# PLE gate projection moved to a seven-product Strassen–Winograd scheme, with the FFN emitting Winograd operands for it

A Trainium2 kernel in Tile, reviewed for correctness before it was run.

## The reference

~~~python
import jax, jax.numpy as jnp
from jax import lax
import numpy as np
D_MODEL = 1024
BATCH = 1
SEQ = 512
DEPTH = 2
N_MIXERS = 2
MLA_HEADS = 8
MLA_Q_LORA = 256
MLA_KV_LORA = 256
MLA_NOPE = 128
MLA_ROPE = 64
MLA_V = 128
ROPE_THETA = 10000.0
Q_BLOCK = 128
HGRN_HEADS = 8
HGRN_DK = D_MODEL // HGRN_HEADS
HGRN_DV = D_MODEL // HGRN_HEADS
HGRN_CHUNK = 64
D_FF = ((8 * D_MODEL // 3 + 255) // 256) * 256
D_PLE = 256
LN_EPS = 1e-5
RMS_EPS = 1e-6
DEEPNORM_ALPHA = (2 * DEPTH) ** 0.25
DEEPNORM_BETA = (8 * DEPTH) ** -0.25
N_MLA_LAYERS = (DEPTH + N_MIXERS - 1) // N_MIXERS
N_HGRN_LAYERS = DEPTH // N_MIXERS
kernel_name = 'hybrid_mla_hgrn2_deepnorm_ple'
def layer_norm(x, g, b):
    xf = x.astype(jnp.float32)
    mu = jnp.mean(xf, axis=-1, keepdims=True)
    var = jnp.mean(jnp.square(xf - mu), axis=-1, keepdims=True)
    y = (xf - mu) * lax.rsqrt(var + LN_EPS) * g.astype(jnp.float32) + b.astype(jnp.float32)
    return y.astype(x.dtype)
def rms_norm(x, g):
    xf = x.astype(jnp.float32)
    y = xf * lax.rsqrt(jnp.mean(jnp.square(xf), axis=-1, keepdims=True) + RMS_EPS) * g.astype(jnp.float32)
    return y.astype(x.dtype)
def rope_tables(positions):
    inv_freq = ROPE_THETA ** (-jnp.arange(0, MLA_ROPE, 2, dtype=jnp.float32) / MLA_ROPE)
    ang = positions.astype(jnp.float32)[..., None] * inv_freq
    return jnp.cos(ang), jnp.sin(ang)
def apply_rope(t, cos, sin):
    half = t.shape[-1] // 2
    t1, t2 = t[..., :half], t[..., half:]
    out = jnp.concatenate([t1 * cos - t2 * sin, t2 * cos + t1 * sin], axis=-1)
    return out.astype(t.dtype)
def mla_mixer(x, cos, sin, w_dqkv, q_norm, kv_norm, w_uq, w_ukv, w_o):
    B, S, _ = x.shape
    H = MLA_HEADS
    down = x @ w_dqkv
    c_q = rms_norm(down[..., :MLA_Q_LORA], q_norm)
    c_kv = rms_norm(down[..., MLA_Q_LORA:MLA_Q_LORA + MLA_KV_LORA], kv_norm)
    k_rope = apply_rope(down[..., MLA_Q_LORA + MLA_KV_LORA:], cos, sin)
    q = (c_q @ w_uq).reshape(B, S, H, MLA_NOPE + MLA_ROPE)
    q_nope = q[..., :MLA_NOPE]
    q_rope = apply_rope(q[..., MLA_NOPE:], cos[:, :, None, :], sin[:, :, None, :])
    kv = (c_kv @ w_ukv).reshape(B, S, H, MLA_NOPE + MLA_V)
    k_nope, v = kv[..., :MLA_NOPE], kv[..., MLA_NOPE:]
    nblk = S // Q_BLOCK
    scale = (MLA_NOPE + MLA_ROPE) ** -0.5
    kpos = jnp.arange(S, dtype=jnp.int32)
    qpos = kpos.reshape(nblk, Q_BLOCK)
    def to_blocks(t):
        return jnp.moveaxis(t.reshape((B, nblk, Q_BLOCK) + t.shape[2:]), 1, 0)
    def attend(blk):
        qn, qr, qp = blk
        s = (jnp.einsum('bqhd,bkhd->bhqk', qn, k_nope)
             + jnp.einsum('bqhr,bkr->bhqk', qr, k_rope)).astype(jnp.float32) * scale
        s = jnp.where(kpos[None, None, None, :] <= qp[None, None, :, None], s, -jnp.inf)
        w = jax.nn.softmax(s, axis=-1).astype(v.dtype)
        return jnp.einsum('bhqk,bkhd->bqhd', w, v)
    o = lax.map(attend, (to_blocks(q_nope), to_blocks(q_rope), qpos))
    o = jnp.moveaxis(o, 0, 1).reshape(B, S, H * MLA_V)
    return o @ w_o
def hgrn2_mixer(x, lb, w_in, out_norm, w_o):
    B, S, _ = x.shape
    H, DK, DV, C = HGRN_HEADS, HGRN_DK, HGRN_DV, HGRN_CHUNK
    proj = x @ w_in
    q = jax.nn.silu(proj[..., :H * DK].astype(jnp.float32)).reshape(B, S, H, DK)
    f = proj[..., H * DK:2 * H * DK].astype(jnp.float32).reshape(B, S, H, DK)
    v = proj[..., 2 * H * DK:2 * H * DK + H * DV].astype(jnp.float32).reshape(B, S, H, DV)
    gate = proj[..., 2 * H * DK + H * DV:]
    lb = lb.reshape(H, DK)
    log_f = jnp.logaddexp(jnp.log(lb), jnp.log1p(-lb) + jax.nn.log_sigmoid(f))
    k = (1.0 - lb) * jax.nn.sigmoid(-f)
    n = S // C
    def to_chunks(t):
        return t.reshape(B, n, C, H, t.shape[-1]).transpose(1, 0, 3, 2, 4)
    causal = jnp.tril(jnp.ones((C, C), dtype=bool))
    def step(state, chunk):
        qc, kc, gc, vc = chunk
        G = jnp.cumsum(gc, axis=2)
        inter = jnp.einsum('bhtd,bhde->bhte', qc * jnp.exp(G), state)
        diff = G[:, :, :, None, :] - G[:, :, None, :, :]
        decay = jnp.exp(jnp.where(causal[:, :, None], diff, -jnp.inf))
        A = jnp.einsum('bhtd,bhsd,bhtsd->bhts', qc, kc, decay)
        intra = jnp.einsum('bhts,bhse->bhte', A, vc)
        G_last = G[:, :, -1:, :]
        new_state = (jnp.exp(G_last[:, :, 0, :])[..., None] * state
                     + jnp.einsum('bhsd,bhse->bhde', kc * jnp.exp(G_last - G), vc))
        return new_state, inter + intra
    s0 = jnp.zeros((B, H, DK, DV), jnp.float32)
    _, o = lax.scan(step, s0, (to_chunks(q), to_chunks(k), to_chunks(log_f), to_chunks(v)))
    o = o.transpose(1, 0, 3, 2, 4).reshape(B, S, H, DV)
    o = rms_norm(o, out_norm.reshape(H, DV))
    o = o * jax.nn.silu(gate.astype(jnp.float32)).reshape(B, S, H, DV)
    return o.reshape(B, S, H * DV).astype(x.dtype) @ w_o
def swiglu_ffn(x, w_in, w_down):
    h = x @ w_in
    g, u = h[..., :D_FF], h[..., D_FF:]
    return (jax.nn.silu(g) * u) @ w_down
def setup_inputs(seed: int = 0) -> dict:
    key = jax.random.key(seed)
    ks = jax.random.split(key, 24)
    def w(k, shape, fan_in, scale=1.0):
        return jax.random.normal(k, shape, jnp.float32) * (fan_in ** -0.5) * scale
    def gain(k, shape):
        return 1.0 + 0.05 * jax.random.normal(k, shape, jnp.float32)
    def bias(k, shape):
        return 0.02 * jax.random.normal(k, shape, jnp.float32)
    NM, NH = N_MLA_LAYERS, N_HGRN_LAYERS
    return {
        'x': jax.random.normal(ks[0], (BATCH, SEQ, D_MODEL), jnp.float32),
        'p': jax.random.normal(ks[1], (DEPTH, BATCH, SEQ, D_PLE), jnp.float32),
        'positions': jnp.tile(jnp.arange(SEQ, dtype=jnp.int32)[None, :], (BATCH, 1)),
        'mla_w_dqkv': w(ks[2], (NM, D_MODEL, MLA_Q_LORA + MLA_KV_LORA + MLA_ROPE), D_MODEL),
        'mla_q_norm': gain(ks[3], (NM, MLA_Q_LORA)),
        'mla_kv_norm': gain(ks[4], (NM, MLA_KV_LORA)),
        'mla_w_uq': w(ks[5], (NM, MLA_Q_LORA, MLA_HEADS * (MLA_NOPE + MLA_ROPE)), MLA_Q_LORA),
        'mla_w_ukv': w(ks[6], (NM, MLA_KV_LORA, MLA_HEADS * (MLA_NOPE + MLA_V)), MLA_KV_LORA),
        'mla_w_o': w(ks[7], (NM, MLA_HEADS * MLA_V, D_MODEL), MLA_HEADS * MLA_V, DEEPNORM_BETA),
        'hgrn_w_in': w(ks[8], (NH, D_MODEL, 2 * HGRN_HEADS * HGRN_DK + 2 * HGRN_HEADS * HGRN_DV), D_MODEL),
        'hgrn_lb_logits': 0.1 * jax.random.normal(ks[9], (DEPTH, HGRN_HEADS * HGRN_DK), jnp.float32),
        'hgrn_out_norm': gain(ks[10], (NH, HGRN_HEADS * HGRN_DV)),
        'hgrn_w_o': w(ks[11], (NH, HGRN_HEADS * HGRN_DV, D_MODEL), HGRN_HEADS * HGRN_DV, DEEPNORM_BETA),
        'ffn_w_in': w(ks[12], (DEPTH, D_MODEL, 2 * D_FF), D_MODEL),
        'ffn_w_down': w(ks[13], (DEPTH, D_FF, D_MODEL), D_FF, DEEPNORM_BETA),
        'ln_mix_g': gain(ks[14], (DEPTH, D_MODEL)),
        'ln_mix_b': bias(ks[15], (DEPTH, D_MODEL)),
        'ln_ffn_g': gain(ks[16], (DEPTH, D_MODEL)),
        'ln_ffn_b': bias(ks[17], (DEPTH, D_MODEL)),
        'ple_w_proj': w(ks[18], (DEPTH, D_PLE, D_MODEL), D_PLE),
        'ple_w_gate': w(ks[19], (DEPTH, D_MODEL, D_MODEL), D_MODEL),
    }
def reference(x, p, positions, mla_w_dqkv, mla_q_norm, mla_kv_norm, mla_w_uq, mla_w_ukv, mla_w_o,
              hgrn_w_in, hgrn_lb_logits, hgrn_out_norm, hgrn_w_o, ffn_w_in, ffn_w_down,
              ln_mix_g, ln_mix_b, ln_ffn_g, ln_ffn_b, ple_w_proj, ple_w_gate):
    cos, sin = rope_tables(positions)
    lb_soft = jax.nn.softmax(hgrn_lb_logits.astype(jnp.float32), axis=0)
    lower_bounds = jnp.cumsum(lb_soft, axis=0) - lb_soft[0:1]
    for i in range(DEPTH):
        j = i // N_MIXERS
        if i % N_MIXERS == 0:
            h = mla_mixer(x, cos, sin, mla_w_dqkv[j], mla_q_norm[j], mla_kv_norm[j],
                          mla_w_uq[j], mla_w_ukv[j], mla_w_o[j])
        else:
            h = hgrn2_mixer(x, lower_bounds[i], hgrn_w_in[j], hgrn_out_norm[j], hgrn_w_o[j])
        x = layer_norm(DEEPNORM_ALPHA * x + h, ln_mix_g[i], ln_mix_b[i])
        x = layer_norm(DEEPNORM_ALPHA * x + swiglu_ffn(x, ffn_w_in[i], ffn_w_down[i]), ln_ffn_g[i], ln_ffn_b[i])
        x = x + jax.nn.sigmoid(x @ ple_w_gate[i]) * (p[i] @ ple_w_proj[i])
    return x
_drawn_inputs = setup_inputs
def setup_inputs(seed=0):
    import zlib
    import numpy as np
    out = dict(_drawn_inputs(seed))
    spreads = {}
    factors = {'mla_q_norm': 8.0, 'mla_kv_norm': 8.0, 'hgrn_lb_logits': 8.0, 'hgrn_out_norm': 6.011}
    for name, (base, spread) in spreads.items():
        noise = np.random.default_rng([zlib.crc32(name.encode()), seed]).standard_normal(out[name].shape)
        drawn = base * np.exp(spread * noise) if base else spread * noise
        out[name] = __import__('jax').numpy.asarray(drawn.astype(out[name].dtype))
    for name, factor in factors.items():
        out[name] = (out[name] * factor).astype(out[name].dtype)
    return out
~~~

## The kernel before

This version passed the check below.

Parts that the change does not touch are left out, as marked.

~~~python
import math
from contextlib import ExitStack
import numpy as np
import concourse.bacc as bacc
import concourse.bass as bass
import concourse.tile as tile
from concourse import mybir
from concourse._compat import with_exitstack
from concourse.bass_utils import run_bass_kernel_spmd
from concourse.masks import make_identity
F32 = mybir.dt.float32
F32R = mybir.dt.float32r
BF16 = mybir.dt.bfloat16
I32 = mybir.dt.int32
U8 = mybir.dt.uint8
AF = mybir.ActivationFunctionType
ALU = mybir.AluOpType
AX = mybir.AxisListType
P = 128
S = 512
D = 1024
NT = S // P
KC = D // P
DEPTH = 2
H = 8
NOPE = 128
ROPE = 64
HALF = ROPE // 2
DFF = 2816
NF = DFF // P
LN_EPS = 1e-5
RMS_EPS = 1e-6
ALPHA = (2 * DEPTH) ** 0.25
SM_SCALE = (NOPE + ROPE) ** -0.5
NLEV = 7
NEG = -1e30
T2 = 4
MID_BUFS = {"ma": 5, "mb": 5}
SLOTS = 14
PSUM_BUFS = {"ps": 3, "sc": 2, "tp": 2, "wg": 1}
def _turn_words(e):
    from decimal import Decimal, getcontext
    getcontext().prec = 60
    pi = Decimal("3.14159265358979323846264338327950288419716939937510582097494")
    t = (Decimal(2) ** e) / (2 * pi)
    t -= t.to_integral_value(rounding="ROUND_HALF_EVEN")
    out = []
    for bits in (12, 24, 36):
        w = (t * 2 ** bits).to_integral_value(rounding="ROUND_HALF_EVEN") / Decimal(2) ** bits
        out.append(float(w))
        t -= w
    return out
def pair_view(u, v):
    assert u.ap == v.ap
    return bass.AP(u.tensor, u.offset, [u.ap[0], (v.offset - u.offset, 2), *u.ap[1:]])
class Rows:
    def __init__(self, b, dt=F32):
        self.z = [b.slot([P, 2, D], dt) for _ in range(NT // 2)]
    def __call__(self, t, cols=slice(None)):
        return self.z[t // 2][:, t % 2, cols]
class Pair:
    def __init__(self, b):
        self.b = b
        self.z = [[b.slot([P, 4, S], F32R) for _ in range(2)] for _ in range(KC // 4)]
    def __call__(self, kc, cols=slice(None)):
        return [z[:, kc % 4, cols] for z in self.z[kc // 4]]
    def sink(self, t, n, ps):
        hi, lo = (z[:, :, t * P:(t + 1) * P] for z in self.z[n])
        self.b.split(hi, lo, ps)
class Winograd:
    def __init__(self, b):
        self.b = b
        two = lambda: [b.slot([P, 2, 4, 256], F32R) for _ in range(2)]
        self.a1, self.s13, self.s24 = two(), two(), two()
        self.a2 = [b.slot([P, 2, 4, 256], F32R) for _ in range(2)]
        self.raw = [b.mid([P, 4, 256]) for _ in range(2)]
        self.at = {}
    def __call__(self, name):
        if name in ("A21", "A22"):
            z = self.a2[name == "A22"]
            return z[:, 0], z[:, 1]
        z, n = {"A11": (self.a1, 0), "A12": (self.a1, 1), "S1": (self.s13, 0), "S3": (self.s13, 1),
                "S2": (self.s24, 0), "S4": (self.s24, 1)}[name]
        return z[0][:, n], z[1][:, n]
    def sink(self, t, n, ps):
        b, nc = self.b, self.b.nc
        cs = slice(t % 2 * P, t % 2 * P + P)
        if t < 2:
            b.split(self.a1[0][:, n, :, cs], self.a1[1][:, n, :, cs], ps)
            nc.scalar.activation(self.raw[n][:, :, cs], ps, AF.Copy)
            return
        b.split(self.a2[n][:, 0, :, cs], self.a2[n][:, 1, :, cs], ps)
        if n == 0:
            a21 = b.small([P, 4, P], tag="t2", bufs=T2)
            nc.scalar.activation(a21, ps, AF.Copy)
            sx = b.mid([P, 2, 4, P], tag="mb")
            nc.vector.tensor_tensor(out=sx[:, 1], in0=self.raw[0][:, :, cs], in1=ps, op=ALU.subtract)
            self.at[t] = a21, sx
            return
        a21, sx = self.at.pop(t)
        sy = b.mid([P, 2, 4, P], tag="mb")
        nc.vector.tensor_tensor(out=sx[:, 0], in0=ps, in1=a21, op=ALU.add)
        nc.vector.tensor_tensor(out=sy[:, 0], in0=ps, in1=sx[:, 1], op=ALU.subtract)
        nc.vector.tensor_tensor(out=sy[:, 1], in0=self.raw[1][:, :, cs], in1=sy[:, 0], op=ALU.subtract)
        b.split(self.s13[0][:, :, :, cs], self.s13[1][:, :, :, cs], sx)
        b.split(self.s24[0][:, :, :, cs], self.s24[1][:, :, :, cs], sy)
class Builder:
    def __init__(self, ctx, tc, ins, out):
        self.tc, self.nc, self.i, self.out = tc, tc.nc, ins, out
        pool = lambda name, **kw: ctx.enter_context(tc.tile_pool(name=name, **kw))
        self.cst = pool("cst", bufs=1)
        self.big = pool("big", bufs=SLOTS)
        self.wp = pool("wp", bufs=5)
        self.t4 = pool("t4", bufs=4)
        self.sm = pool("sm", bufs=4)
        self.ps = pool("ps", bufs=4, space=bass.MemoryType.PSUM)
        self.n = 0
        self.pend = []
    def nm(self, s):
        self.n += 1
        return f"{s}_{self.n}"
    def bank(self, tag="ps"):
        return self.ps.tile([P, 512], F32, tag=tag, bufs=PSUM_BUFS[tag], name=self.nm(tag))
    def slot(self, shape, dt=F32):
        return self.big.tile(shape, dt, tag="big", bufs=SLOTS, name=self.nm("big"))
    def mid(self, shape, dt=F32, tag="ma"):
        return self.t4.tile(shape, dt, tag=tag, bufs=MID_BUFS[tag], name=self.nm(tag))
    def small(self, shape, dt=F32, tag="sm", bufs=4):
        return self.sm.tile(shape, dt, tag=tag, bufs=bufs, name=self.nm(tag))
    def split(self, hi, lo, src, eng=None):
        self.nc.scalar.activation(hi, src, AF.Copy)
        (eng or self.nc.vector).tensor_tensor(out=lo, in0=src, in1=hi.bitcast(F32), op=ALU.subtract)
    def split_dma(self, hi, lo, raw, src):
        self.nc.scalar.activation(hi, raw, AF.Copy)
        self.nc.scalar.activation(lo, hi.bitcast(F32), AF.Copy, scale=-1.0)
        self.nc.gpsimd.dma_start(lo, src, accum_op=ALU.add)
    def unit(self, src, pool=False):
        raw = self.wp.tile([P, 1024], F32, tag="raw", bufs=3, name=self.nm("raw"))
        self.nc.sync.dma_start(raw, src)
        hi = self.wp.tile([P, 1024], F32R, tag="whi", bufs=5, name=self.nm("whi"))
        lo = self.wp.tile([P, 1024], F32R, tag="wlo", bufs=5, name=self.nm("wlo"))
        self.split(hi, lo, raw, self.nc.gpsimd if pool else None)
        return hi, lo
    def mm3(self, ps, a, b, start, stop, more=False):
        mm = self.nc.tensor.matmul
        mm(ps, a[0], b[0], start=start, stop=False, skip_group_check=more)
        mm(ps, a[0], b[1], start=False, stop=False, skip_group_check=more)
        mm(ps, a[1], b[0], start=False, stop=stop, skip_group_check=more)
    def rstd(self, src, mul, eps, n):
        nc = self.nc
        v = self.small([P, n], tag="rv")
        nc.vector.tensor_scalar(out=v, in0=src, scalar1=mul, scalar2=eps, op0=ALU.mult, op1=ALU.add)
        r = self.small([P, n], tag="rr")
        nc.gpsimd.tensor_tensor(out=r, in0=v, in1=self.mhalf[:, :n], op=ALU.pow)
        return r
    def consts(self):
        nc, cst = self.nc, self.cst
        warm = self.small([P, 1], tag="warm", bufs=1)
        nc.vector.memset(warm, 0.0)
        nc.scalar.activation(warm, warm, AF.Sin)
        self.mhalf = cst.tile([P, 8], F32, name="mhalf")
        nc.vector.memset(self.mhalf, -0.5)
        self.ident = cst.tile([P, P], F32, name="ident")
        make_identity(nc, self.ident)
        self.identb = cst.tile([P, P], BF16, name="identb")
        nc.vector.tensor_copy(self.identb, self.ident)
        self.cmask = cst.tile([P, P], BF16, name="cmask")
        nc.vector.memset(self.cmask, 0.0)
        nc.gpsimd.affine_select(out=self.cmask, in_=self.cmask, pattern=[[-1, P]], compare_op=ALU.is_ge,
                                fill=NEG, base=0, channel_multiplier=1)
        self.cmask_r = cst.tile([P, P], BF16, name="cmask_r")
        nc.vector.memset(self.cmask_r, 0.0)
        nc.gpsimd.affine_select(out=self.cmask_r, in_=self.cmask_r, pattern=[[1, P]], compare_op=ALU.is_ge,
                                fill=NEG, base=0, channel_multiplier=-1)
        self.lmask = cst.tile([P, NLEV, 2, P // 2], U8, name="lmask")
        self.lb = cst.tile([P, H], F32, name="lb")
        self.oml = cst.tile([P, H], F32, name="oml")
    def load_small(self):
        nc = self.nc
        pos = self.small([P, NT], I32, tag="posi", bufs=1)
        nc.sync.dma_start(pos, self.i["positions"])
        invf = self.small([P, HALF], tag="invf", bufs=1)
        nc.sync.dma_start(invf, self.i["inv_freq"])
        lg = self.small([P, DEPTH, H], tag="lg", bufs=1)
        nc.sync.dma_start(lg, self.i["lb_logits"])
        self.rope_tables(pos, invf)
        self.lower_bounds(lg)
    def rope_tables(self, pos, invf):
        v = self.nc.vector
        W = [P, NT, HALF]
        cs = self.mid([P, 2, NT, HALF], tag="mb")
        self.cos, self.sin = cs[:, 0], cs[:, 1]
        tmp = self.mid([P, 5, NT, HALF])
        posf = self.small([P, NT], tag="posf", bufs=1)
        v.tensor_copy(posf, pos)
        rem, acc, pc, prod, frac = (tmp[:, k] for k in range(5))
        v.tensor_tensor(out=rem, in0=posf[:, :, None].broadcast_to(W), in1=invf[:, None, :].broadcast_to(W), op=ALU.mult)
        first = True
        for e in (20, 8, -4):
            magic = 1.5 * 2.0 ** (23 + e)
            v.tensor_scalar(out=pc, in0=rem, scalar1=magic, scalar2=magic, op0=ALU.add, op1=ALU.subtract)
            v.tensor_tensor(out=rem, in0=rem, in1=pc, op=ALU.subtract)
            c = [w * 2.0 ** -e for w in _turn_words(e)]
            v.tensor_scalar(out=prod, in0=pc, scalar1=c[0], scalar2=None, op0=ALU.mult)
            v.tensor_scalar(out=frac, in0=prod, scalar1=1.5 * 2.0 ** 23, scalar2=1.5 * 2.0 ** 23, op0=ALU.add, op1=ALU.subtract)
            v.tensor_tensor(out=prod, in0=prod, in1=frac, op=ALU.subtract)
            if first:
                v.tensor_copy(acc, prod)
            else:
                v.tensor_tensor(out=acc, in0=acc, in1=prod, op=ALU.add)
            first = False
            for w in c[1:]:
                v.scalar_tensor_tensor(out=acc, in0=pc, scalar=w, in1=acc, op0=ALU.mult, op1=ALU.add)
        v.scalar_tensor_tensor(out=acc, in0=rem, scalar=1.0 / (2 * math.pi), in1=acc, op0=ALU.mult, op1=ALU.add)
        lim = 0.49999997
        for dst, shift in ((self.cos, 0.25), (self.sin, 0.0)):
            v.tensor_scalar(out=prod, in0=acc, scalar1=shift, scalar2=None, op0=ALU.add)
            v.tensor_scalar(out=frac, in0=prod, scalar1=1.5 * 2.0 ** 23, scalar2=1.5 * 2.0 ** 23, op0=ALU.add, op1=ALU.subtract)
            v.tensor_tensor(out=prod, in0=prod, in1=frac, op=ALU.subtract)
            v.tensor_scalar(out=prod, in0=prod, scalar1=lim, scalar2=-lim, op0=ALU.min, op1=ALU.max)
            self.nc.scalar.activation(dst, prod, AF.Sin, scale=2 * math.pi)
    def lower_bounds(self, lg):
        v = self.nc.vector
        t = lambda tag: self.small([P, H], tag=tag, bufs=1)
        mx, e, s = t("lb_m"), self.small([P, DEPTH, H], tag="lb_e", bufs=1), t("lb_s")
        v.tensor_tensor(out=mx, in0=lg[:, 0], in1=lg[:, 1], op=ALU.max)
        v.tensor_tensor(out=e, in0=lg, in1=mx[:, None, :].broadcast_to([P, DEPTH, H]), op=ALU.subtract)
        self.nc.scalar.activation(e, e, AF.Exp)
        v.tensor_tensor(out=s, in0=e[:, 0], in1=e[:, 1], op=ALU.add)
        v.reciprocal(s, s)
        v.tensor_tensor(out=e, in0=e, in1=s[:, None, :].broadcast_to([P, DEPTH, H]), op=ALU.mult)
        v.tensor_tensor(out=s, in0=e[:, 0], in1=e[:, 1], op=ALU.add)
        v.tensor_tensor(out=self.lb, in0=s, in1=e[:, 0], op=ALU.subtract)
        v.tensor_scalar(out=self.oml, in0=self.lb, scalar1=-1.0, scalar2=1.0, op0=ALU.mult, op1=ALU.add)
    def to_feat(self, src, sink, t, n):
        ps = self.bank("tp")
        for c in range(4):
            self.nc.tensor.transpose(out=ps[:, c * P:(c + 1) * P], in_=src[:, c * P:(c + 1) * P], identity=self.ident)
        sink(t, n, ps.rearrange("p (c t) -> p c t", t=P))
    def defer(self, *args):
        self.pend.append(args)
    def flush(self):
        for args in self.pend:
            self.to_feat(*args)
        self.pend = []
    def ln_params(self, idx, slot=False):
        if slot:
            z = self.slot([P, 2, D])
        gb = (z[:, 0], z[:, 1]) if slot else (self.mid([P, D]), self.mid([P, D]))
        for n in range(2):
            self.nc.sync.dma_start(gb[n], self.i["ln"][2 * idx + n])
        return gb
    def ln_half(self, x, t, n, ps, st):
        xs = x(t, slice(n * 512, (n + 1) * 512))
        self.nc.vector.scalar_tensor_tensor(out=xs, in0=xs, scalar=ALPHA, in1=ps, op0=ALU.mult, op1=ALU.add,
                                            accum_out=st[:, n:n + 1])
    def ln_finish(self, x, t, st, gb, sink):
        nc, v = self.nc, self.nc.vector
        junk = self.small([P, D], BF16, tag="t2", bufs=T2)
        v.tensor_tensor(out=st[:, 2:3], in0=st[:, 0:1], in1=st[:, 1:2], op=ALU.add)
        v.tensor_scalar(out=st[:, 2:3], in0=st[:, 2:3], scalar1=-1.0 / D, scalar2=None, op0=ALU.mult)
        nc.scalar.activation(junk, x(t), AF.Square, bias=st[:, 2:3], accum_out=st[:, 3:4])
        r = self.rstd(st[:, 3:4], 1.0 / D, LN_EPS, 1)
        for n in range(2):
            sl = slice(n * 512, (n + 1) * 512)
            xs = x(t, sl)
            v.scalar_tensor_tensor(out=xs, in0=xs, scalar=st[:, 2:3], in1=gb[0][:, sl], op0=ALU.add, op1=ALU.mult)
        for n in range(2):
            sl = slice(n * 512, (n + 1) * 512)
            xs = x(t, sl)
            v.scalar_tensor_tensor(out=xs, in0=xs, scalar=r, in1=gb[1][:, sl], op0=ALU.mult, op1=ALU.add)
            self.defer(xs, sink, t, n)
    def new_stats(self):
        return self.small([P, 4], tag="lnst", bufs=6)
    def rows(self, lhs, units, consume, cut=()):
        for t in range(NT):
            n = 256 if t in cut else 512
            for c in range(0, 512, n):
                ps = self.bank()[:, :n]
                for u, w in enumerate(units):
                    for k in range(2):
                        kc = 2 * u + k
                        a = lhs(kc, slice(t * P, (t + 1) * P))
                        b = [z[:, k * 512 + c:k * 512 + c + n] for z in w]
                        self.mm3(ps, a, b, kc == 0, kc == KC - 1)
                self.flush()
                consume(t, slice(c, c + n), ps)
    def out_proj(self, lhs, src, x, ln):
        xT = Winograd(self)
        gb = self.ln_params(ln)
        st = [self.new_stats() for _ in range(NT)]
        self.rows(lhs, [self.unit(src[0, u]) for u in range(4)], lambda t, c, ps: self.ln_half(x, t, 0, ps, st[t]))
        def fin(t, c, ps):
            self.ln_half(x, t, 1, ps, st[t])
            self.ln_finish(x, t, st[t], gb, xT.sink)
        self.rows(lhs, [self.unit(src[1, u], u % 2 == 0) for u in range(4)], fin)
        return xT
    def gate_up(self, l, xT):
        nc, v = self.nc, self.nc.vector
        win = self.i["ffn_w_in"][l]
        hT = []
        N = 256
        def prep(j):
            ra, rb = (self.wp.tile([P, 1024], F32, tag="raw", bufs=3, name=self.nm("raw")) for _ in range(2))
            nc.sync.dma_start(ra, win[j, 0])
            nc.sync.dma_start(rb, win[j, 1])
            wt = lambda tag: self.wp.tile([P, 1024], F32R, tag=tag, bufs=5, name=self.nm(tag))
            h1, l1 = wt("whi"), wt("wlo")
            self.split_dma(h1, l1, ra, win[j, 0])
            ta, tb = self.mid([P, 1024]), self.mid([P, 1024])
            lo, up = slice(0, 512), slice(512, 1024)
            v.tensor_tensor(out=ta[:, up], in0=rb[:, up], in1=rb[:, lo], op=ALU.subtract)
            v.tensor_tensor(out=ta[:, lo], in0=rb[:, lo], in1=ra[:, lo], op=ALU.subtract)
            v.tensor_tensor(out=tb[:, lo], in0=ta[:, up], in1=ra[:, lo], op=ALU.add)
            v.tensor_tensor(out=tb[:, up], in0=tb[:, lo], in1=ra[:, up], op=ALU.subtract)
            b22 = self.mid([P, 2, 512], F32R)
            self.split_dma(b22[:, 0], b22[:, 1], rb[:, up], win[j, 1][:, up])
            h2, l2 = wt("whi"), wt("wlo")
            self.split(h2, l2, ta)
            h3, l3 = self.mid([P, 1024], F32R, "mb"), self.mid([P, 1024], F32R, "mb")
            self.split(h3, l3, tb)
            return {"B11": (h1[:, lo], l1[:, lo]), "B21": (h1[:, up], l1[:, up]), "B22": (b22[:, 0], b22[:, 1]),
                    "T1": (h2[:, lo], l2[:, lo]), "T3": (h2[:, up], l2[:, up]),
                    "T2": (h3[:, lo], l3[:, lo]), "T4": (h3[:, up], l3[:, up])}
        def product(ps, s, t, more=False):
            for kc in range(4):
                self.mm3(ps[:, :N], [z[:, kc * P:(kc + 1) * P] for z in t], [z[:, kc] for z in s],
                         kc == 0 and not more, kc == 3, more)
        def out(j):
            if j < 20 and j % 4 == 0:
                hT.append(self.slot([P, 4, S]))
            elif j == 20:
                hT.append(self.mid([P, 2, S]))
            return hT[j // 4][:, j % 4]
        def plain(h, w, half):
            ps = [self.bank(), self.bank()]
            for q in range(2):
                for kc in range(KC):
                    self.mm3(ps[q][:, :N], [z[:, kc * P:(kc + 1) * P] for z in w[q]],
                             [z[:, kc % 4] for z in xT(f"A{half + 1}{kc // 4 + 1}")], kc == 0, kc == KC - 1)
            g = self.small([P, N], tag="part", bufs=7)
            nc.scalar.activation(g, ps[0][:, :N], AF.Silu)
            v.tensor_tensor(out=h[:, half * N:(half + 1) * N], in0=ps[1][:, :N], in1=g, op=ALU.mult)
        def block(j):
            w = prep(j)
            h = out(j)
            part = lambda: self.small([P, N], tag="part", bufs=7)
            copy = lambda dst, src: nc.scalar.activation(dst, src[:, :N], AF.Copy)
            A, B = self.bank(), self.bank("sc")
            g0 = part()
            product(A, xT("A11"), w["B11"])
            copy(g0, A)
            product(B, xT("A12"), w["B21"])
            v.tensor_tensor(out=g0, in0=B[:, :N], in1=g0, op=ALU.add)
            nc.scalar.activation(g0, g0, AF.Silu)
            C = self.bank()
            u0, u1 = part(), part()
            product(C, xT("S1"), w["T1"])
            copy(u1, C)
            product(A, xT("S2"), w["T2"], True)
            copy(u0, A)
            d = self.bank("wg")
            product(d, xT("A22"), w["T4"])
            g1 = part()
            copy(g1, d)
            product(C, xT("S4"), w["B22"], True)
            v.tensor_tensor(out=u0, in0=C[:, :N], in1=u0, op=ALU.add)
            v.tensor_tensor(out=h[:, :N], in0=u0, in1=g0, op=ALU.mult)
            product(A, xT("S3"), w["T3"], True)
            v.tensor_tensor(out=g1, in0=A[:, :N], in1=g1, op=ALU.subtract)
            v.tensor_tensor(out=u1, in0=A[:, :N], in1=u1, op=ALU.add)
            nc.scalar.activation(g1, g1, AF.Silu)
            v.tensor_tensor(out=h[:, N:], in0=u1, in1=g1, op=ALU.mult)
        hs = [out(j) for j in range(2)]
        ws = [[self.unit(win[j, q], True) for q in range(2)] for j in range(2)]
        for half in range(2):
            for j in range(2):
                plain(hs[j], ws[j], half)
                self.flush()
        for j in range(2, NF):
            block(j)
        return hT
    def ffn(self, l, x, xT, ln):
        hT = self.gate_up(l, xT)
        gb = self.ln_params(ln, True)
        yT = Pair(self)
        acc = [(self.bank(f), self.bank(g)) for f, g in (("tp", "tp"), ("sc", "sc"), ("ps", "ps"), ("ps", "wg"))]
        NL = 3
        def hsplit(k):
            h = self.mid([P, 2, S], F32R)
            self.split(h[:, 0], h[:, 1], hT[k // 4][:, k % 4, :])
            return h[:, 0], h[:, 1]
        def part(k, t, h, w):
            for n in range(2):
                self.mm3(acc[t][n], [z[:, t * P:(t + 1) * P] for z in h],
                         [z[:, n * 512:(n + 1) * 512] for z in w], k == 0, k == NF - 1)
        for k in range(NF - NL):
            w, h = self.unit(self.i["ffn_w_down"][l, k]), hsplit(k)
            for t in range(NT):
                part(k, t, h, w)
        last = [(k, self.unit(self.i["ffn_w_down"][l, k]), hsplit(k)) for k in range(NF - NL, NF)]
        for t in range(NT):
            for k, w, h in last:
                part(k, t, h, w)
            self.flush()
            st = self.new_stats()
            for n in range(2):
                self.ln_half(x, t, n, acc[t][n], st)
            self.ln_finish(x, t, st, gb, yT.sink)
        return yT
    def ple(self, l, x, xT, last):
        nc = self.nc
        praw = self.mid([P, 2, S])
        nc.sync.dma_start(praw, self.i["p"][l])
        pT = (self.mid([P, 2, S], F32R), self.mid([P, 2, S], F32R))
        self.split(pT[0], pT[1], praw)
        pp = Rows(self)
        yT = None if last else Pair(self)
        for n in range(2):
            w = self.unit(self.i["ple_w_proj"][l, n])
            for t in range(NT):
                ps = self.bank()
                for k in range(2):
                    self.mm3(ps, [z[:, k, t * P:(t + 1) * P] for z in pT], [z[:, k * 512:(k + 1) * 512] for z in w], k == 0, k == 1)
                nc.scalar.activation(pp(t, slice(n * 512, (n + 1) * 512)), ps, AF.Copy)
        self.flush()
        for n in range(2):
            def fin(t, c, ps):
                sg = self.small([P, 512], tag="t2", bufs=T2)[:, c]
                c = slice(n * 512 + c.start, n * 512 + c.stop)
                nc.scalar.activation(sg, ps, AF.Sigmoid)
                xs = x(t, c)
                nc.vector.tensor_tensor(out=sg, in0=sg, in1=pp(t, c), op=ALU.mult)
                nc.vector.tensor_tensor(out=xs, in0=xs, in1=sg, op=ALU.add)
                if yT is None:
                    nc.sync.dma_start(self.out[:, t, c], xs)
                else:
                    self.defer(xs, yT.sink, t, n)
            self.rows(xT, [self.unit(self.i["ple_w_gate"][l, n, u]) for u in range(4)], fin, (NT - 1,) if last and n else ())
        return yT
    def rotate(self, dst, t1, t2, cos, sin, shape):
        v = self.nc.vector
        tmp = self.mid([P, 4, int(np.prod(shape[1:]))])
        a, b, c, d = (tmp[:, k] for k in range(4))
        r = lambda z: z.rearrange("p (a b) -> p a b", b=HALF)
        v.tensor_tensor(out=r(a), in0=t1, in1=cos, op=ALU.mult)
        v.tensor_tensor(out=r(b), in0=t2, in1=sin, op=ALU.mult)
        v.tensor_tensor(out=r(c), in0=t2, in1=cos, op=ALU.mult)
        v.tensor_tensor(out=r(d), in0=t1, in1=sin, op=ALU.mult)
        self.nc.gpsimd.tensor_tensor(out=dst[:, :, 0, 0:HALF], in0=r(a), in1=r(b), op=ALU.subtract)
        self.nc.gpsimd.tensor_tensor(out=dst[:, :, 0, HALF:ROPE], in0=r(c), in1=r(d), op=ALU.add)
        self.nc.scalar.activation(dst[:, :, 1, :], dst[:, :, 0, :], AF.Copy)
    def mla(self):
        nc = self.nc
        i = self.i
        gn = self.mid([P, 512])
        xr = [self.slot([P, 4, S]) for _ in range(2)]
        xT = Pair(self)
        dq = [(self.bank(f), self.bank(g)) for f, g in (("tp", "tp"), ("sc", "sc"), ("ps", "ps"), ("ps", "wg"))]
        def down(kc, t, w):
            for n in range(2):
                self.mm3(dq[t][n][:, :288], xT(kc, slice(t * P, (t + 1) * P)),
                         [z[:, n * 288:(n + 1) * 288] for z in w], kc == 0, kc == KC - 1)
        NL = 3
        ws = []
        for kc in range(KC):
            xk = xr[kc // 4][:, kc % 4]
            nc.sync.dma_start(xk, i["xT"][:, kc])
            raw = self.wp.tile([P, 576], F32, tag="raw", bufs=3, name=self.nm("raw"))
            nc.sync.dma_start(raw, i["mla_w_dqkv"][kc])
            self.split(*xT(kc), xk)
            w = [self.wp.tile([P, 576], F32R, tag=g, bufs=5, name=self.nm(g)) for g in ("whi", "wlo")]
            self.split(w[0], w[1], raw)
            ws.append(w)
            if kc < KC - NL:
                for t in range(NT):
                    down(kc, t, w)
            if kc == 2:
                self.load_small()
                nc.sync.dma_start(gn, i["mla_norm"])
        kr = self.mid([P, NT, ROPE])
        cT = [self.slot([P, 4, S], F32R) for _ in range(2)]
        csink = lambda t, n, ps: self.split(*(z[:, :, t * P:(t + 1) * P] for z in cT), ps)
        cns = []
        for t in range(NT):
            for kc in range(KC - NL, KC):
                down(kc, t, ws[kc])
            if t >= 2:
                self.to_feat(cns[t - 2], csink, t - 2, 0)
            ss = self.small([P, 2], tag="ss")
            junk = self.small([P, D], BF16, tag="t2", bufs=T2)
            for n in range(2):
                nc.scalar.activation(junk[:, :256], dq[t][n][:, :256], AF.Square, accum_out=ss[:, n:n + 1])
            r = self.rstd(ss, 1.0 / 256, RMS_EPS, 2)
            cn = self.small([P, 512], tag="t2", bufs=T2)
            for n in range(2):
                sl = slice(n * 256, (n + 1) * 256)
                nc.vector.scalar_tensor_tensor(out=cn[:, sl], in0=dq[t][n][:, :256], scalar=r[:, n:n + 1], in1=gn[:, sl],
                                               op0=ALU.mult, op1=ALU.mult)
                nc.vector.tensor_copy(kr[:, t, n * HALF:(n + 1) * HALF], dq[t][n][:, 256:288])
            cns.append(cn)
        cq = [z[:, 0:2] for z in cT]
        ckv = [z[:, 2:4] for z in cT]
        qs = [self.slot([P, 4, S], F32R) for _ in range(2)]
        vt = (Rows(self, F32R), Rows(self, F32R))
        wr = self.unit(i["mla_w_qr"])
        wv = [self.unit(i["mla_w_v"][n]) for n in range(2)]
        def rope_q(t):
            ps = self.bank()
            for k in range(2):
                self.mm3(ps, [z[:, k, t * P:(t + 1) * P] for z in cq], [z[:, k * 512:(k + 1) * 512] for z in wr], k == 0, k == 1)
            qd = self.mid([P, H, 2, ROPE])
            pv = ps.rearrange("p (h r) -> p h r", r=ROPE)
            cb_ = self.cos[:, t][:, None, :].broadcast_to([P, H, HALF])
            sb_ = self.sin[:, t][:, None, :].broadcast_to([P, H, HALF])
            self.rotate(qd, pv[:, :, :HALF], pv[:, :, HALF:], cb_, sb_, [P, H, HALF])
            return qd
        def rope_qT(t, qd):
            for g in range(2):
                qp = self.bank("tp")
                for h in range(4):
                    nc.tensor.transpose(out=qp[:, h * P:(h + 1) * P], in_=qd[:, 4 * g + h].rearrange("p a b -> p (a b)"), identity=self.ident)
                q3 = qp.rearrange("p (h t) -> p h t", t=P)
                dst = qs[g][:, :, t * P:(t + 1) * P]
                nc.scalar.activation(dst, q3, AF.Copy)
                nc.vector.tensor_tensor(out=dst[64:], in0=q3[64:], in1=dst[64:].bitcast(F32), op=ALU.subtract)
        def values(t):
            for n in range(2):
                ps = self.bank()
                for k in range(2):
                    self.mm3(ps, [z[:, k, t * P:(t + 1) * P] for z in ckv], [z[:, k * 512:(k + 1) * 512] for z in wv[n]], k == 0, k == 1)
                sl = slice(n * 512, (n + 1) * 512)
                self.split(vt[0](t, sl), vt[1](t, sl), ps)
        krd = self.mid([P, NT, 2, ROPE])
        kk = self.slot([P, 2, S], F32R)
        k1, k2 = kk[:, 0], kk[:, 1]
        qd = {}
        for t in range(NT):
# ... lines 539 to 544 left out
            if t:
                rope_qT(t - 1, qd[t - 1])
        kps = self.bank("tp")
        for t in range(NT):
            nc.tensor.transpose(out=kps[:, t * P:(t + 1) * P], in_=krd[:, t].rearrange("p a b -> p (a b)"), identity=self.ident)
        self.split(k1, k2, kps)
        oT = Pair(self)
        nope = {}
        wqk = {}
        def project(h, q):
            if h % 2 == 0 and q == 0:
                wqk[h // 2] = [z.rearrange("p (h q k f) -> p h q k f", h=2, q=2, k=2) for z in self.unit(i["mla_w_qk"][h // 2])]
            ps = self.bank()
            for k in range(2):
                self.mm3(ps, [z[:, h % 2, q, k] for z in wqk[h // 2]], [z[:, k] for z in (cq, ckv)[q]], k == 0, k == 1)
            tt = self.mid([P, 2, S], F32R)
            self.split(tt[:, 0], tt[:, 1], ps)
            nope[h, q] = (tt[:, 0], tt[:, 1])
        def softmax(h, t):
            nk = (t + 1) * P
            ts = slice(t * P, (t + 1) * P)
            ps = self.bank("sc")
            self.mm3(ps[:, :nk], [z[:, ts] for z in nope[h, 0]], [z[:, :nk] for z in nope[h, 1]], True, False)
            nc.tensor.matmul(ps[:, :nk], qs[h // 4][:, h % 4, ts], k1[:, :nk], start=False, stop=False)
            nc.tensor.matmul(ps[:, :nk], qs[h // 4][:, h % 4, ts], k2[:, :nk], start=False, stop=False)
            nc.tensor.matmul(ps[:, ts], self.identb, (self.cmask, self.cmask_r)[t % 2], start=False, stop=True)
            mx = self.small([P, 4], tag="mx")
            nc.vector.tensor_reduce(out=mx[:, 0:1], in_=ps[:, :nk], op=ALU.max, axis=AX.X)
            nc.vector.tensor_scalar(out=mx[:, 1:2], in0=mx[:, 0:1], scalar1=-SM_SCALE, scalar2=None, op0=ALU.mult)
            ex = self.small([P, 512], tag="t2", bufs=T2)
            nc.scalar.activation(ex[:, :nk], ps[:, :nk], AF.Exp, bias=mx[:, 1:2], scale=SM_SCALE, accum_out=mx[:, 2:3])
# ... lines 576 to 597 left out
        LAG = 3
# ... lines 599 to 615 left out
    def hgrn(self, xT):
# ... lines 617 to 625 left out
        for n in range(2):
            def fin(t, c, ps):
                a_.activation(vv(t, slice(n * 512, (n + 1) * 512)), ps, AF.Copy)
            self.rows(xT, [self.unit(i["hgrn_w_v"][n, u]) for u in range(4)], fin)
# ... lines 630 to 636 left out
        for p in range(H // 2):
            if p % 2 == 0:
                bt = [self.slot([P, 2, 2 * S]) for _ in range(2)]
                Q, K, A, F = (z[:, c] for z in bt for c in range(2))
            else:
                Q, K, A, F = (self.mid([P, 2 * S]) for _ in range(4))
# ... lines 643 to 672 left out
            for lev in range(NLEV):
                w = 1 << lev
                nb = S // w
                X = self.small([P, 512], tag="t2", bufs=T2)
# ... lines 677 to 695 left out
                F = Fn
# ... lines 697 to 729 left out
        for n in range(2):
            def fin(t, c, ps):
                sg = self.small([P, 512], tag="t2", bufs=T2)
                a_.activation(sg, ps, AF.Silu)
# ... lines 734 to 816 left out
def kernel(**inputs):
    nc = bacc.Bacc("TRN2", target_bir_lowering=False, num_devices=1, dynamic_dma_scratch_size=1024)
    arrays = layouts(**inputs)
    ins = {k: nc.dram_tensor(k, v.shape, mybir.dt.from_np(v.dtype), kind="ExternalInput").ap() for k, v in arrays.items()}
    out = nc.dram_tensor("out", (P, NT, D), F32, kind="ExternalOutput").ap()
# ... lines 822 to 827 left out
~~~

## The change

The gate matmul `x @ ple_w_gate` is replaced by a 2x2 block Strassen–Winograd product, so seven block products do the work of eight. `ffn` now returns a `Winograd` operand set built with `plain=False`, which leaves out the A21 split because nothing needs it. The new `square` method loads the four weight blocks, forms T1 to T4 and accumulates shared products in PSUM. It hands each finished output tile to `fin`, which applies the sigmoid gate and adds to `x`.

~~~diff
--- before.py
+++ after.py
@@ -67,13 +67,14 @@
     def sink(self, t, n, ps):
         hi, lo = (z[:, :, t * P:(t + 1) * P] for z in self.z[n])
         self.b.split(hi, lo, ps)
 class Winograd:
-    def __init__(self, b):
+    def __init__(self, b, plain=True):
         self.b = b
+        self.plain = plain
         two = lambda: [b.slot([P, 2, 4, 256], F32R) for _ in range(2)]
         self.a1, self.s13, self.s24 = two(), two(), two()
-        self.a2 = [b.slot([P, 2, 4, 256], F32R) for _ in range(2)]
+        self.a2 = [b.slot([P, 2, 4, 256], F32R) if n or plain else None for n in range(2)]
         self.raw = [b.mid([P, 4, 256]) for _ in range(2)]
         self.at = {}
     def __call__(self, name):
         if name in ("A21", "A22"):
@@ -88,9 +89,10 @@
         if t < 2:
             b.split(self.a1[0][:, n, :, cs], self.a1[1][:, n, :, cs], ps)
             nc.scalar.activation(self.raw[n][:, :, cs], ps, AF.Copy)
             return
-        b.split(self.a2[n][:, 0, :, cs], self.a2[n][:, 1, :, cs], ps)
+        if n or self.plain:
+            b.split(self.a2[n][:, 0, :, cs], self.a2[n][:, 1, :, cs], ps)
         if n == 0:
             a21 = b.small([P, 4, P], tag="t2", bufs=T2)
             nc.scalar.activation(a21, ps, AF.Copy)
             sx = b.mid([P, 2, 4, P], tag="mb")
@@ -284,8 +286,77 @@
                         b = [z[:, k * 512 + c:k * 512 + c + n] for z in w]
                         self.mm3(ps, a, b, kc == 0, kc == KC - 1)
                 self.flush()
                 consume(t, slice(c, c + n), ps)
+    def square(self, xT, src, consume):
+        nc, v = self.nc, self.nc.vector
+        def load(i, j, tag):
+            z = []
+            for u in range(2):
+                r = self.mid([P, 1024], tag=tag) if tag != "raw" else self.wp.tile([P, 1024], F32, tag="raw", bufs=3, name=self.nm("raw"))
+                nc.sync.dma_start(r, src[j, 2 * i + u])
+                z.append(r)
+            return z
+        wt = lambda tag: self.wp.tile([P, 1024], F32R, tag=tag, bufs=5, name=self.nm(tag))
+        def given(z, i, j):
+            w = [(wt("whi"), wt("wlo")) for _ in range(2)]
+            for u in range(2):
+                self.split_dma(*w[u], z[u], src[j, 2 * i + u])
+            return w
+        def made(z):
+            w = [(wt("whi"), wt("wlo")) for _ in range(2)]
+            for u in range(2):
+                self.split(*w[u], z[u])
+            return w
+        def product(ps, s, w, more=False):
+            for t in range(2):
+                for kc in range(4):
+                    self.mm3(ps[t], [z[:, kc, t * P:(t + 1) * P] for z in s],
+                             [z[:, kc % 2 * 512:kc % 2 * 512 + 512] for z in w[kc // 2]],
+                             kc == 0 and not more, kc == 3, more)
+        def comb(out, a, b, op):
+            for u in range(2):
+                v.tensor_tensor(out=out[u], in0=a[u], in1=b[u], op=op)
+        def keep(ps, tag):
+            z = self.wp.tile([P, 2, 512], F32, tag="raw", bufs=3, name=self.nm("raw")) if tag == "raw" else \
+                self.mid([P, 2, 512], tag=tag)
+            for t in range(2):
+                nc.scalar.activation(z[:, t], ps[t], AF.Copy)
+            return z
+        A, B = [self.bank(), self.bank()], [self.bank("sc"), self.bank("sc")]
+        r11 = load(0, 0, "ma")
+        w = given(r11, 0, 0)
+        product(A, xT("A11"), w)
+        g0 = keep(A, "raw")
+        r21 = load(1, 0, "mb")
+        w = given(r21, 1, 0)
+        product(B, xT("A12"), w)
+        for t in range(2):
+            consume(t, 0, g0[:, t], B[t], ALU.add)
+        r12 = load(0, 1, "ma")
+        r22 = load(1, 1, "mb")
+        t1 = [self.wp.tile([P, 1024], F32, tag="raw", bufs=3, name=self.nm("raw")) for _ in range(2)]
+        comb(t1, r12, r11, ALU.subtract)
+        t3, t2, t4 = r12, r11, r21
+        comb(t3, r22, r12, ALU.subtract)
+        comb(t2, t3, r11, ALU.add)
+        comb(t4, t2, r21, ALU.subtract)
+        d = [self.bank("sc"), self.bank("sc")]
+        product(d, xT("A22"), made(t4))
+        g1 = keep(d, "mb")
+        C = [self.bank(), self.bank("wg")]
+        product(C, xT("S1"), made(t1))
+        u1 = keep(C, "ma")
+        product(A, xT("S2"), made(t2), True)
+        u0 = keep(A, "raw")
+        product(C, xT("S4"), given(r22, 1, 1), True)
+        for t in range(2):
+            consume(t, 1, u0[:, t], C[t], ALU.add)
+        w = made(t3)
+        product(A, xT("S3"), w, True)
+        for t in range(2):
+            consume(2 + t, 0, g1[:, t], A[t], ALU.subtract)
+            consume(2 + t, 1, u1[:, t], A[t], ALU.add)
     def out_proj(self, lhs, src, x, ln):
         xT = Winograd(self)
         gb = self.ln_params(ln)
         st = [self.new_stats() for _ in range(NT)]
@@ -382,9 +453,9 @@
         return hT
     def ffn(self, l, x, xT, ln):
         hT = self.gate_up(l, xT)
         gb = self.ln_params(ln, True)
-        yT = Pair(self)
+        yT = Winograd(self, False)
         acc = [(self.bank(f), self.bank(g)) for f, g in (("tp", "tp"), ("sc", "sc"), ("ps", "ps"), ("ps", "wg"))]
         NL = 3
         def hsplit(k):
             h = self.mid([P, 2, S], F32R)
@@ -423,21 +494,21 @@
                 for k in range(2):
                     self.mm3(ps, [z[:, k, t * P:(t + 1) * P] for z in pT], [z[:, k * 512:(k + 1) * 512] for z in w], k == 0, k == 1)
                 nc.scalar.activation(pp(t, slice(n * 512, (n + 1) * 512)), ps, AF.Copy)
         self.flush()
-        for n in range(2):
-            def fin(t, c, ps):
-                sg = self.small([P, 512], tag="t2", bufs=T2)[:, c]
-                c = slice(n * 512 + c.start, n * 512 + c.stop)
-                nc.scalar.activation(sg, ps, AF.Sigmoid)
-                xs = x(t, c)
-                nc.vector.tensor_tensor(out=sg, in0=sg, in1=pp(t, c), op=ALU.mult)
-                nc.vector.tensor_tensor(out=xs, in0=xs, in1=sg, op=ALU.add)
-                if yT is None:
-                    nc.sync.dma_start(self.out[:, t, c], xs)
-                else:
-                    self.defer(xs, yT.sink, t, n)
-            self.rows(xT, [self.unit(self.i["ple_w_gate"][l, n, u]) for u in range(4)], fin, (NT - 1,) if last and n else ())
+        def fin(t, n, s, ps, op):
+            c = slice(n * 512, (n + 1) * 512)
+            sg = self.small([P, 512], tag="t2", bufs=T2)
+            nc.vector.tensor_tensor(out=sg, in0=ps, in1=s, op=op)
+            nc.scalar.activation(sg, sg, AF.Sigmoid)
+            xs = x(t, c)
+            nc.vector.tensor_tensor(out=sg, in0=sg, in1=pp(t, c), op=ALU.mult)
+            nc.vector.tensor_tensor(out=xs, in0=xs, in1=sg, op=ALU.add)
+            if yT is None:
+                nc.sync.dma_start(self.out[:, t, c], xs)
+            else:
+                self.defer(xs, yT.sink, t, n)
+        self.square(xT, self.i["ple_w_gate"][l], fin)
         return yT
     def rotate(self, dst, t1, t2, cos, sin, shape):
         v = self.nc.vector
         tmp = self.mid([P, 4, int(np.prod(shape[1:]))])
~~~

## The check

The check is the build for the chip, then a run in the instruction-level simulator with its race detector on. The run must end, and the outputs must be finite and agree with the reference within bounds. The ways it can end:

A. it passes
B. a data race: two accesses to the same memory (SBUF, PSUM or DRAM) that nothing orders, a PSUM bank conflict among them
C. a semaphore race: a wait that different increments can meet, or an increment or clear that is not ordered with a wait and can change what the wait sees
D. deadlock or hang: instructions wait on each other for ever, whether the build finds the cycle, the simulator stops, or the run times out
E. NaN or inf turns up in an output or on the way
F. wrong values: finite, but they differ from the reference by more than the check allows
G. a read of memory that was never written or still holds another tile's data, or an access out of bounds
H. the build refuses the kernel: no space, an operand or instruction that the hardware rules do not allow, or a check of the builder such as low-precision accumulation
I. the chip stops the program with an error

## The review, before the run

**Algebra.** `comb` gives T1 = B12−B11, T3 = B22−B12 (over r12), T2 = T3+B11 (over r11) and T4 = T2−B21 (over r21). Each overwrite follows the last need of the old value. A collects A11·B11, then S2·T2, then S3·T3. C collects S1·T1, then S4·B22. The four `consume` groups give the four output blocks, with the same signs as `block` in `gate_up`. `src[j, 2 * i + u]` and `w[kc // 2]` agree with the old `rows` layout. Safe.

**PSUM.** A takes two `ps` banks, C takes one `ps` and `wg`, and B then d take `sc`. That is 3/2/1, with `tp` left free. Later products use start=False in banks that no other group restarted. Per the Trainium skill, "PSUM — Partial Sum Buffer", the written bits stay set and the product adds. Safe.

**Mid tiles.**
- `ma` in `square`: r11 2 + r12 2 + u1 1 = 5 of 5.
- `mb` in `square`: r21 2 + r22 2 + g1 1 = 5 of 5.
- `ma` in the FFN tail: three `hsplit` tiles + two `Winograd.raw` = 5.
- `ma` at the start of `ple`: two raw + praw + two pT = 5.
- `raw`: g0 + two t1 = 3; u0 comes after g0 is consumed.
- `whi`/`wlo`: at most two products' weights, 4 of 5.

All tight, but every release comes earlier in program order.

**Big slots.** In the FFN, x 2 + hT 5 + gb 1 + yT 7 = 15 on paper. yT is first written only after every `hsplit` has read hT, so at most 14 are needed. In `ple`, x 2 + xT 7 + pp 2 = 11. The four yT slots are needed only at the first sink.

**Dtypes and SWDGE.** `split_dma` has the same form as in `gate_up`, and the accumulating DMA is issued from gpsimd. Safe.

**Deferred transposes: the least trusted place.** In layer 0, `fin` ends with `self.defer(xs, yT.sink, t, n)`, which only appends to `self.pend`. The old loop ran through `rows`, which calls `self.flush()` after each tile's matmuls. When `ple` returned, only (t=3, n=1) was still pending.

`square` contains no `flush`. The one in `ple` comes before it, ahead of any of these defers. All eight entries, (0,0) to (3,1), are therefore pending when `return yT` runs, and no byte of yT's four tiles has been written.

The first visible consumer is `self.rows(xT, [self.unit(i["hgrn_w_v"][n, u]) ...], fin)` in `hgrn`. For t=0, `rows` issues 8 kc × 3 = 24 matmuls reading `lhs(kc, slice(0, 128))`. Only then does it call `self.flush()`. The old leftover touched columns 384:512, which t=0 does not read, so the order was harmless. Now columns 0:128 are themselves still pending.

Tile derives dependencies from traced order, so it sees a read with no writer before it and a write-after-read later. It will not move the write ahead of the read. Those matmuls read memory that yT never wrote, which is either NaN fill or bytes of an earlier tile.

Only a flush among the unseen lines at the head of `hgrn` or in the driver would rescue this. The old pipelining did not need one there. Depending on how Tile treats a read before the first write, the build could instead report a slot deadlock or refuse the kernel.

Layer 1 takes the `yT is None` path and stores directly, so it is unaffected.

**Numerics.** The hi/lo split is the same as in the FFN's Winograd path. No concern.

Chances: A 15, B 2, C 1, D 10, E 6, F 5, G 50, H 10, I 1.

Forecast: G.

## The result

The version read memory that it had not written, or went out of bounds.

~~~text
RuntimeError: Attempt to read data for sbuf tensor big_954_5882 (id: 728) accessed memory that's potentially conflicting with
  - big_713_4251 (line 127, id: 525)
~~~

## The repair

A later version passed the same check. Against the failing version:

~~~diff
--- before.py
+++ after.py
@@ -307,18 +307,19 @@
             for u in range(2):
                 self.split(*w[u], z[u])
             return w
         def product(ps, s, w, more=False):
             for t in range(2):
                 for kc in range(4):
                     self.mm3(ps[t], [z[:, kc, t * P:(t + 1) * P] for z in s],
                              [z[:, kc % 2 * 512:kc % 2 * 512 + 512] for z in w[kc // 2]],
                              kc == 0 and not more, kc == 3, more)
+            self.flush()
         def comb(out, a, b, op):
             for u in range(2):
                 v.tensor_tensor(out=out[u], in0=a[u], in1=b[u], op=op)
         def keep(ps, tag):
             z = self.wp.tile([P, 2, 512], F32, tag="raw", bufs=3, name=self.nm("raw")) if tag == "raw" else \
                 self.mid([P, 2, 512], tag=tag)
             for t in range(2):
                 nc.scalar.activation(z[:, t], ps[t], AF.Copy)
             return z
~~~

## Why

**The fault.** `fin` in `ple` ends with `self.defer(xs, yT.sink, t, n)`. That call only appends to `self.pend`; the transposes and the writes into `yT` happen when `flush` runs `to_feat`. The old loop went through `rows`, which calls `self.flush()` after each tile's matmuls, so only (3,1) was still pending when `ple` returned. The new `square` replaces that loop and contains no `flush`. The one flush in `ple` stands before `self.square(xT, self.i["ple_w_gate"][l], fin)`, ahead of every defer made there.

**Order of events in layer 0.** `square` calls `consume` eight times, in the order (0,0), (1,0), (0,1), (1,1), (2,0), (2,1), (3,0), (3,1). All eight sinks are pending at `return yT`, and none of the four tiles of the `Pair` has been written.

The first reader printed is the value projection in `hgrn`, through `rows`. For t = 0, `rows` issues 8 × 3 = 24 matmuls on columns 0:128 of those tiles, and only then calls `self.flush()`. The read therefore comes before the first write in program order, and no dependency can hold it back.

**The message.** A tile gets its slot at its first write, and here that write follows the reads. A read that runs early finds bytes still belonging to an earlier tile of the tag. That fits the message: the read for `big_954_5882` touched memory "potentially conflicting with" `big_713_4251`, and both are tiles made by `slot`.

**The repair.** One line, `self.flush()` at the end of `product`, removes the fault; the rest of the hunk is context. Counted over the seven products:
- A11 and A12 find `pend` empty.
- A22 flushes (0,0) and (1,0).
- S1, S2 and S4 find `pend` empty.
- S3 flushes (0,1) and (1,1).

At return, columns 0:256 of all four tiles have been written. Four sinks remain, for t = 2 and t = 3, which write columns 256:512. The t = 0 matmuls of `rows` do not read those, and the flush that follows writes them before t = 2 is reached. This is the old one-step lag, now four entries deep, and in order as long as `rows`, starting at t = 0, is the first reader.

The transposes use the two `tp` banks, which `square` leaves free. At the first of these flushes the slots are x 2, pp 2, xT at most 5 (`a1` has been read for the last time, and the A22 tile by the product just issued) and two of yT: at most 11 of 14.

**A cure, not a silencer.** The data is written before it is read, and the later version passes the value comparison as well. The Winograd algebra, the weight loads, the buffer counts and `Winograd(self, False)` are untouched by the repair and were not at fault.

The repair also ties the message to `yT`. In layer 1 `yT` is `None`, so nothing is deferred inside `square` and the new call does nothing. Its only effect is on when layer 0's `yT` tiles are written.

**Not settled.** The lines at the head of `hgrn` are left out, so the exact instruction that was refused is not shown, nor which of the four tiles `big_954_5882` is. What `big_713_4251` held is not shown either.

## On a chip

Yes, by the code: nothing orders the first matmuls after the writes of `yT`, so they would multiply whatever bytes lay in the slot. If the first reader is the printed value projection, tokens 0 to 127 get wrong entries in value columns 0:512 without an error (the n = 1 pass comes after the flush), and the recurrent state carries them to later tokens; not run on a chip.

## The review in hindsight

The forecast and the cause were right. The step that decided it was to ask where deferred work is drained once `rows` is gone, count "All eight entries, (0,0) to (3,1)" as pending, and then read `rows` closely enough to see that its flush follows the t = 0 matmuls. Comparing with the old leftover (columns 384:512, not read at t = 0) explained why the same order had been harmless before.

One slot count held for the version reviewed but stops short of a repaired one. On slots in `ple` the review wrote "x 2 + xT 7 + pp 2 = 11. The four yT slots are needed only at the first sink", and left the sum there. In the version reviewed no sink runs until after `square`, when all of xT has been read, so the statement holds. With a flush inside `square` the plain sum would be 11 + 4 = 15, over the 14 slots. What closes it in a version that flushes inside `square` is that both `a1` tiles have been read for the last time after the A12 product; that step was not written down. It did not affect the forecast.

## What to carry to other kernels

When a loop is replaced by a new routine, list the side effects the old loop carried, above all the draining of a queue of deferred work, and find where the new routine does each. Count the entries still pending at return, and compare the columns they will write with what the next consumer reads before its own flush. A leftover that was harmless because it covered only the last tile becomes a read before write once it covers a tile that the next consumer reads before its own flush.
